# A change to a kernel

A Trainium2 kernel in raw Bass. Each change is traced through the code before it is run; then its result is given, and at the end why.

## The inputs

From the reference program:

~~~python
D_MODEL = 1024
BATCH = 1
SEQ = 512
DEPTH = 1
CHUNK = 64
BAND_CHUNKS = 9
ATTN_HEADS = 8
HEAD_DIM = 64
ATTN_WIDTH = ATTN_HEADS * HEAD_DIM
POOL_WINDOWS = (2, 4, 8, 16)
POOL_GROUPS = len(POOL_WINDOWS)
POOL_WIDTH = D_MODEL // 2
POOL_GROUP_DIM = POOL_WIDTH // POOL_GROUPS
MAX_REL_DIST = 256
N_REL = 2 * MAX_REL_DIST + 1
D_FF = 2816
CONV_WIDTH = 3
N_BRANCH = 2
IN_WIDTH = 3 * ATTN_WIDTH + POOL_WIDTH + N_BRANCH * D_MODEL
EPS = 1e-6
D_MIX = D_MODEL
D_PLE = 256
DA = D_MIX // 2
HA = 4
DA_V = DA // HA
DA_QK = DA_V // 2
DB = D_MIX - DA
HB = 16
DB_H = DB // HB
D_IN = 3 * DA + 3 * DB
GRID_W = 64
WIN_R = 8
WIN_C = 16
Q_COLS = 16
K_COLS = 32
ROPE_THETA = 10000.0
Q_BLOCK = 128
NEG = -1e30
N_GROUPS = 4
EXPERTS_PER_GROUP = 8
N_EXPERTS = N_GROUPS * EXPERTS_PER_GROUP
TOP_K = 2
D_EXPERT = 512
MOE_BLOCK = 128
_drawn_inputs = setup_inputs
def setup_inputs(seed=0):
    out = dict(first_inputs(seed))
    for name, value in second_inputs(seed + 1).items():
        if name != "x":
            out[name + "_2"] = value
    return out
def setup_inputs(seed=0):
    import zlib
    import numpy as np
    out = dict(_drawn_inputs(seed))
    spreads = {}
    factors = {'b_gate': 7.363,
     'rel_bias': 3.162,
     'conv_b': 3.314,
     'g_mix_2': 3.873,
     'g_qa_2': 4.955,
     'g_ka_2': 4.646,
     'lam_q1_2': 3.019,
     'g_sub_2': 5.012,
     'g_qb_2': 8.0,
     'g_kb_2': 8.0,
     'rpb_2': 5.716,
     'g_ffn_2': 3.219,
     'g_plg_2': 32.985,
     'g_ple_2': 35.725}
    for name, (base, spread) in spreads.items():
        noise = np.random.default_rng([zlib.crc32(name.encode()), seed]).standard_normal(out[name].shape)
        drawn = base * np.exp(spread * noise) if base else spread * noise
        out[name] = __import__('jax').numpy.asarray(drawn.astype(out[name].dtype))
    for name, factor in factors.items():
        out[name] = (out[name] * factor).astype(out[name].dtype)
    return out
~~~

## The kernel

This version passes the check below. Parts that the changes do not touch are left out, as marked.

~~~python
import itertools
from collections import deque
from contextlib import ExitStack
import numpy as np
import concourse.bass as bass
from concourse import mybir
F32 = mybir.dt.float32
F32R = mybir.dt.float32r
I32 = mybir.dt.int32
ACT = mybir.ActivationFunctionType
ALU = mybir.AluOpType
AX = mybir.AxisListType.X
NTOK, D = 512, 1024
TT, KD = 4, 8
UNIT = 2048
# ... lines 16 to 52 left out
for _n, _w in (("ident", 128), ("eps", 1), ("tri", 128), ("ones", 128), ("iota", 64), ("thr", 8), ("cnt", 64),
# ... lines 54 to 89 left out
class Psum:
    def __init__(self):
        self.filled, self.emptied, self.at, self.turn = [0] * 8, [0] * 8, {}, 0
    def put(self, key, banks=range(8), counted=True):
        b = banks[self.turn % len(banks)]
        self.turn += 1
        self.at[key] = (b, self.filled[b], self.emptied[b])
        self.filled[b] += counted
        self.emptied[b] += 1
class Steps:
    def __init__(self, sem):
        self.sem, self.n = sem, 0
    def mark(self, ins):
        ins.then_inc(self.sem, 1)
        self.n += 1
def build(nc, x_d, wd, w1_d, w3_d, w2_d, cols_d, rows_d, cst_d, wr_d, wpg_d, pT_d, tb_d, nb_d, out_d):
    with ExitStack() as ctx:
        def sb(name, shape, dt=F32):
            return ctx.enter_context(nc.sbuf_tensor(name, shape, dt))
        def sem(name):
            return ctx.enter_context(nc.semaphore(name))
# ... lines 111 to 127 left out
        HTH, HTL = overlay("HTH", HT0, KD, NTOK), overlay("HTL", HT0 + 4096, KD, NTOK)
# ... lines 129 to 134 left out
        S = overlay("S", A0 + 8192, TT, 4 * C)
# ... lines 136 to 144 left out
        M = sb("M", [128, M_SZ])
# ... lines 146 to 155 left out
        ident = con("ident")
# ... lines 157 to 166 left out
        def region(o, *shape):
            return mem(R0 + o, *shape)
# ... lines 169 to 186 left out
        act_own, dve_own, pool_own = (Steps(sem(n)) for n in ("act_own", "dve_own", "pool_own"))
        n_sqrt, n_scaled, n_hi, n_keep_hi, n_keep_lo, n_gained, n_root = (
            sem(n) for n in ("n_sqrt", "n_scaled", "n_hi", "n_keep_hi", "n_keep_lo", "n_gained", "n_root"))
        r_sq, r_sqrt, r_y, xadd = (sem(n) for n in ("r_sq", "r_sqrt", "r_y", "xadd"))
        d_gain_first, d_gain, one_set = sem("d_gain_first"), sem("d_gain"), sem("one_set")
        u_zero, pooled, mix_hi = sem("u_zero"), sem("pooled"), sem("mix_hi")
        a_exp, a_norm, a_pv, ya_hi = (sem(n) for n in ("a_exp", "a_norm", "a_pv", "ya_hi"))
        mixed, mt_hi, mt_lo = sem("mixed"), sem("mt_hi"), sem("mt_lo")
        f_c1, f_gelu, f_prod, f_hi, f_lo = (sem(n) for n in ("f_c1", "f_gelu", "f_prod", "f_hi", "f_lo"))
# ... lines 196 to 203 stand in the diff
        m_s, m_sw, m_yh = sem("m_s"), sem("m_sw"), sem("m_yh")
        pl_row, pl_sum, pl_sqrt, d_pn, d_xs = (sem(n) for n in ("pl_row", "pl_sum", "pl_sqrt", "d_pn", "d_xs"))
        d_ple = [sem(f"d_ple{t}") for t in range(TT)]
        ple_d = nc.dram_tensor("ple_raw", (NTOK, D), F32).ap()
        xs_d = nc.dram_tensor("xs_parts", (2, 128, TT, D), F32).ap()
        g_sig, g_sum = sem("g_sig"), sem("g_sum")
        ps = Psum()
# ... lines 211 to 236 left out
        for i in range(len(ATT) + 3):
# ... lines 238 to 250 left out
            if i >= 3 and (i - 3) % 8 == 0:
                ps.put(("ao", (i - 3) // 8), [4 + 2 * ((i - 3) // 8 % 2)], counted=False)
# ... lines 253 to 307 left out
        for i in range(len(DIF) + 3):
# ... lines 309 to 319 left out
            if i >= 3 and (i - 3) % 4 == 0:
                ps.put(("do", (i - 3) // 4), [6 + (i - 3) // 4 % 2], counted=False)
            if i in OA_EARLY:
                ps.put(("oa", OA_EARLY[i]), [4 + OA_EARLY[i]])
            if i == NBR_FROM:
                for hp in range(2):
                    ps.put(("ns", 0, hp), [1 + hp])
        NBR = [(hg, j) for hg in range(4) for j in range(4)]
        OA_AT = {0: 2, 2: 3}
        VJ_AT = {0: range(0, 4), 1: range(4, 8)}
        VJ_FIRST, VJ_ACT, VJ_DVE = (0, 1), {0: (4, 5, 6)}, {0: (2,), 2: (3, 7)}
        O2A_IN = ((4, 5), (6, 7), (8, 9), (11, 12), (14, 15), (16, 16), (17, 17), (18, 18))
        O2A_PARTS, O2A_SUM = {}, {}
        for n, steps in enumerate(O2A_IN):
            for low, i in enumerate(steps):
# ... lines 335 to 341 stand in the diff
                for hp in range(2):
                    ps.put(("ns", i, hp), [NBR_BANKS["ns"][hp]])
            for v in VJ_AT.get(i, ()):
                ps.put(("vj", v), [NBR_BANKS["vj"][v]])
            if i in OA_AT:
                ps.put(("oa", OA_AT[i]), [NBR_BANKS["oa"][OA_AT[i]]])
            for t, h, low in O2A_PARTS.get(i, ()):
# ... lines 349 to 355 stand in the diff
        out2_banks = [1, 2, 6, 0, 5, 3, 4, 7]
        for t in range(TT):
            for h in range(2):
                ps.put(("o2", t, h), [out2_banks[2 * t + h]])
        for t in range(TT):
            for h in range(2):
# ... lines 362 to 417 left out
        def claim(e, key):
            b, _, emptied = ps.at[key]
            if emptied:
                e.wait_ge(out_of[b], emptied)
            return bank[b], full[b]
# ... lines 423 to 426 left out
        def held(key):
            b = ps.at[key][0]
            return bank[b], out_of[b]
        def fills_of(key):
            return full[ps.at[key][0]]
        def taken(e, key):
            b, _, n = ps.at[key]
            e.wait_ge(out_of[b], n + 1)
# ... lines 435 to 489 left out
        for g, (_, u) in enumerate(QK):
# ... lines 491 to 521 left out
        def split_act(e, n):
            hi, _ = split_bufs(n)
            unit_ready(e, n)
            e.activation(hi[:, :], slots[slot_of[n]], ACT.Copy).then_inc(split_hi_done, 1)
        def split_dve(e, n):
            hi, lo = split_bufs(n)
            e.wait_ge(split_hi_done, split_index(n) + 1)
            e.tensor_tensor(lo[:, :], slots[slot_of[n]], hi[:, :], ALU.subtract).then_inc(split_lo_done, 1)
# ... lines 530 to 536 left out
        def parts(key, k):
            hi, lo = split_bufs(unit[key])
            return (v[:, :].rearrange("p (k n) -> p k n", k=k) for v in (hi, lo))
        FACC = region(6144, 4, 1024)
        XNT = area(8192, 8, 512)
        NORM_XS = ([region(8256 + 1024 * i, 1024) for i in range(4)], [region(1024 * i, 1024) for i in range(2)],
                   [FACC[:, t, :] for t in range(TT)], [*(region(o, 1024) for o in (5120, 8192, 9216)), rowb[:, :]],
                   [area(15360 + 1024 * i, 1024) for i in range(3)])
        GAIN = (region(4096, 1024), region(4096, 1024), region(12288, 1024), region(12288, 1024), rowb)
# ... lines 546 to 553 left out
        def load_gain(e, R):
            o = BIG[GAIN_OF[R]]
            e.dma_start(GAIN[R][:, :], rows_d[:, o:o + D].to_broadcast([128, D])).then_inc(d_gain if R else d_gain_first, 16)
        def norm_act(e, R, t, s):
# ... lines 558 to 573 left out
            if s == 3 and R != 3:
                for h in range(2):
                    b, _ = filled(e, ("n", R, t, h))
                    e.activation(HTH[ht_place(t, h)], b[:, :].rearrange("p (k n) -> p k n", k=4), ACT.Copy).then_inc(n_hi, 1)
            if s == 3 and R == 3:
                b, empties = filled(e, ("n", 3, t, 0))
                e.activation(XNT[ht_place(t, 0)], b[:, :].rearrange("p (k n) -> p k n", k=4), ACT.Copy).then_inc(empties, 1)
        def norm_dve(e, R, t, s):
            ss, sq, r = NORM_ST[R][t]
            if s == 1:
                e.wait_ge(n_sqrt, 4 * R + t + 1)
                dve_own.mark(e.reciprocal(r, sq))
# ... lines 586 to 591 left out
            if s == 4 and R != 3:
                for h in range(2):
                    b, empties = held(("n", R, t, h))
                    e.wait_ge(n_hi, 2 * (NORM_N[R] + t) + h + 1)
                    e.tensor_tensor(HTL[ht_place(t, h)], b[:, :].rearrange("p (k n) -> p k n", k=4), HTH[ht_place(t, h)],
                                    ALU.subtract).then_inc(empties, 1)
# ... lines 598 to 600 left out
        def keep_act(e, t):
            e.wait_ge(n_scaled, 4 * 3 + t + 1)
            filled(e, ("o2a", 3, 1))
            e.activation(XSH[:, t, :], norm_xs(3, t), ACT.Copy).then_inc(n_keep_hi, 1)
        def keep_dve(e, t):
# ... lines 606 to 608 left out
            e.tensor_tensor(XSL[:, t, :], norm_xs(3, t), XSH[:, t, :], ALU.subtract).then_inc(n_keep_lo, 1)
        def norm_pe(e, R, t):
            if R != 4:
                e.wait_ge(n_scaled, 4 * R + t + 1)
            for h in range(2):
# ... lines 614 to 616 left out
                for k in range(4):
                    at = (4 * h + k) * 128
                    m = e.transpose(b[:, k * 128:(k + 1) * 128], norm_xs(R, t)[:, at:at + 128], ident)
# ... lines 620 to 676 left out
        def gemm3_T(e, key, n0, out, fills, hi, lo, k0=0):
# ... lines 678 to 737 left out
        def evac_act(e, dst, key, scale=None):
            b, empties = filled(e, key)
            e.activation(dst, b[:, :], ACT.Copy, **({} if scale is None else {"scale": scale})).then_inc(empties, 1)
# ... lines 741 to 766 left out
        def load_row(e, name):
            o = BIG[name]
            e.dma_start(rowb[:, :], rows_d[:, o:o + D].to_broadcast([128, D])).then_inc(d_rowb, 16)
        def first_loads_pool(e):
# ... lines 771 to 774 left out
            e.dma_start(rows[:, :], rows_d[:, 3072:3072 + NROWS].to_broadcast([128, NROWS])).then_inc(d_rows, 16)
# ... lines 776 to 779 left out
            e.dma_start(PL_GAIN, rows_d[:, o:o + D].to_broadcast([128, D])).then_inc(d_pT, 16)
# ... lines 781 to 910 left out
        ATT_ST = [[stat() for _ in range(3)] for _ in ATT]
# ... lines 912 to 972 left out
        def att_act(e):
            e.wait_ge(split_lo_done, NS)
            for i in range(len(ATT) + 3):
                if i < len(ATT):
                    nk = 128 * (ATT[i][1] + 1)
                    nm, rs, rr = ATT_ST[i]
# ... lines 979 to 981 left out
                    e.activation(P_BUF[i % 3][:, 0:nk], SC[i % 2][:, 0:nk], ACT.Exp, scale=-1.0, bias=nm,
                                 accum_out=rs).then_inc(a_exp, 1)
                if 2 <= i <= len(ATT) + 1:
# ... lines 985 to 989 left out
                    e.activation(PT_BUF[j % 3][:, 0:nk], b[:, 0:nk], ACT.Copy).then_inc(empties, 1)
                if i in YA_AT:
                    hp = YA_AT[i]
                    e.wait_ge(a_pv, 8 * hp + 8)
                    e.activation(ya[0][hp], held(("ao", hp))[0][:, :], ACT.Copy).then_inc(ya_hi, 1)
# ... lines 995 to 1000 left out
                if i in MIX_AT:
                    g = MIX_AT[i]
                    b, _ = filled(e, ("mix", g))
                    e.activation(yb[0][g], b[:, :], ACT.Copy, scale=col("pool_scale", g)).then_inc(mix_hi, 1)
        def att_dve(e):
            for i in range(len(ATT) + 3):
                if i < len(ATT):
                    h, qt = ATT[i]
                    nk = 128 * (qt + 1)
                    nm, rs, rr = ATT_ST[i]
# ... lines 1011 to 1016 left out
                if 1 <= i <= len(ATT):
                    j = i - 1
                    nk = 128 * (ATT[j][1] + 1)
                    nm, rs, rr = ATT_ST[j]
# ... lines 1021 to 1023 left out
                    e.tensor_scalar(P_BUF[j % 3][:, 0:nk], P_BUF[j % 3][:, 0:nk], rr, None, ALU.mult).then_inc(a_norm, 1)
                if i in YA_AT:
# ... lines 1026 to 1028 left out
                    e.tensor_tensor(ya[1][hp], b[:, :], ya[0][hp], ALU.subtract).then_inc(empties, 1)
# ... lines 1030 to 1035 left out
                if i in MIX_AT:
# ... lines 1037 to 1039 left out
                    e.scalar_tensor_tensor(out=yb[1][g], in0=b[:, :], scalar=col("pool_scale", g), in1=yb[0][g],
                                           op0=ALU.mult, op1=ALU.subtract).then_inc(empties, 1)
        def att_pool(e):
# ... lines 1043 to 1048 left out
            for g in range(4):
# ... lines 1050 to 1053 left out
                cur, lo, w = U[:, g, :], 0, 2 << g
# ... lines 1055 to 1067 left out
                e.tensor_tensor(pl, pl, U[:, g, 16:528], ALU.subtract).then_inc(pooled, 1)
# ... lines 1069 to 1076 left out
        def gate_pe(e):
            for i in range(4):
                split_ready(e, ("ap", i))
                for q, y in enumerate((ya, yb)):
# ... lines 1081 to 1083 left out
                    for j in range(2):
                        if i == q == 0:
                            y_pe(e, j, bank[ps.at["y", 0, 0, j][0]], [3]).then_inc(fills_of(("y", 0, 0, j)), 1)
# ... lines 1087 to 1094 left out
        def gate_act(e):
# ... lines 1096 to 1100 left out
            for i in range(4):
                if i:
                    next_split_act(e, ("ap", i))
                for q, name in enumerate(("ga", "gb")):
# ... lines 1105 to 1115 left out
                    if i == 3 and q == 0:
                        filled(e, ("y", 3, 1, 1))
                        for n in range(4):
                            e.wait_ge(mixed, n + 1)
                            e.activation(MIXH[:, n, :], MT[:, n, :], ACT.Copy).then_inc(mt_hi, 1)
            for n in range(4, 8):
                e.wait_ge(mixed, n + 1)
                filled(e, ("g", 3, 1, 1))
                e.activation(HTH[:, n, :], MT[:, n, :], ACT.Copy).then_inc(mt_hi, 1)
# ... lines 1125 to 1127 left out
        def mix_tok(e, key, j, t, out):
            wh, wl = parts(key, 4)
            for k in range(4):
                hi, lo = mix_parts(4 * j + k)
# ... lines 1132 to 1141 left out
        def gate_dve(e):
            next_split_dve(e, ("ga", 0))
            e.wait_ge(a_pv, len(ATT))
            for i in range(4):
                if i:
                    next_split_dve(e, ("ap", i))
                for q, name in enumerate(("ga", "gb")):
# ... lines 1149 to 1157 left out
                    if i == 3 and q == 0:
                        for n in range(4):
                            e.wait_ge(mt_hi, n + 1)
                            e.tensor_tensor(MIXL[:, n, :], MT[:, n, :], MIXH[:, n, :], ALU.subtract).then_inc(mt_lo, 1)
            for n in range(4, 8):
                e.wait_ge(mt_hi, n + 1)
                e.tensor_tensor(HTL[:, n, :], MT[:, n, :], HTH[:, n, :], ALU.subtract).then_inc(mt_lo, 1)
# ... lines 1165 to 1286 left out
        def high_act(e, n):
# ... lines 1288 to 1290 left out
            e.activation(AH[:, n % NATILE, :], ZG[n % 4], ACT.Copy).then_inc(f_hi, 1)
# ... lines 1292 to 1334 left out
        def ffn_pool(e):
            for n in range(NTILE):
# ... lines 1337 to 1340 left out
                e.tensor_tensor(AL[:, n % NATILE, :], ZG[n % 4], AH[:, n % NATILE, :], ALU.subtract).then_inc(f_lo, 1)
# ... lines 1342 to 1478 left out
        def qk_scale_dve(e, x):
# ... lines 1480 to 1487 left out
            e.tensor_tensor(QN[x % 5].rearrange("p (h d) -> p h d", h=8), b[:, :].rearrange("p (h d) -> p h d", h=8),
                            r.unsqueeze(2).to_broadcast([128, 8, 64]), ALU.mult).then_inc(empties, 1)
# ... lines 1490 to 1507 left out
        def woven_pe(e, key, j):
            if j == 0:
                claim(e, key)
            b, fills = held(key)[0], fills_of(key)
# ... lines 1512 to 1523 left out
        def woven_act(e, key):
# ... lines 1525 to 1535 left out
            e.activation(qb_place(G, t), b[:, :], ACT.Copy).then_inc(empties, 1)
# ... lines 1537 to 1542 left out
        def vb_act(e, key):
            for dst, src, last, empties in vb_parts(e, key):
                a = e.activation(dst, src, ACT.Copy)
# ... lines 1546 to 1562 left out
        def qb_scale_dve(e, G):
            ss, sq, r = QB_ST[G - 2]
            e.wait_ge(h_sqrt, 8 + G - 1)
            dve_own.mark(e.reciprocal(r, sq))
            e.wait_ge(dve_own.sem, dve_own.n)
            for t in range(TT):
                taken(e, ("h", G, t))
                q3 = qb_place(G, t).rearrange("p (h d) -> p h d", h=16)
                e.tensor_tensor(q3, q3, r[:, 16 * t:16 * t + 16].unsqueeze(2).to_broadcast([128, 16, 32]), ALU.mult).then_inc(h_qn, 1)
        OR = region(10240, 4, 512)
# ... lines 1573 to 1575 left out
        QM = [region(2048 * i, 4, 512) for i in range(2)]
# ... lines 1577 to 1579 left out
        DIF_ST = [[stat(2), stat(2), stat(3)] for _ in DIF]
        OA_ST = [stat(16) for _ in range(3)]
        gs_, exp_one = stat(), stat()
        def load_nb(e, hg):
            e.dma_start(NB[hg % 2], nb_d[hg, :, :].rearrange("p (h j k) -> p h j k", h=4, j=3)).then_inc(d_nb[hg % 2], 16)
# ... lines 1585 to 1587 left out
        def spread(e, hg):
            for hh in range(4):
                src = qbT[32 * hh:32 * hh + 32, hg, :].rearrange("p (r j c) -> p j r c", j=4, c=16)
                dst = QM[hg % 2][32 * hh:32 * hh + 32, hh, :].rearrange("p (j r c) -> p j r c", j=4, c=16)
                e.tensor_copy(dst, src).then_inc(q_spread, 1)
            e.wait_ge(q_spread, 4 * hg + 4)
        def dif_pool(e):
# ... lines 1595 to 1598 left out
            for hg in range(2):
                pool_own.mark(e.memset(QM[hg], 0.0))
                e.wait_ge(pool_own.sem, pool_own.n)
                spread(e, hg)
        def dif_pe(e):
            for i in range(len(DIF) + 3):
# ... lines 1605 to 1615 left out
                if 2 <= i <= len(DIF) + 1:
                    b, fills = claim(e, ("dt", i - 2))
                    e.wait_ge(d_w, i - 1)
                    for k in range(4):
                        m = e.transpose(b[:, k * 128:(k + 1) * 128], E1[(i - 2) % 3][:, k * 128:(k + 1) * 128], ident)
# ... lines 1621 to 1626 left out
                if i >= 3:
# ... lines 1628 to 1634 left out
                    for k in range(4):
                        m = e.matmul(held(("do", h))[0][:, qt * 128:(qt + 1) * 128], WT[(i - 3) % 3][:, k * 128:(k + 1) * 128],
# ... lines 1637 to 1642 left out
        def oa_pe(e, h):
            b, fills = claim(e, ("oa", h))
            e.wait_ge(o_norm, h + 1)
            for t in range(TT):
                m = e.transpose(b[:, t * 128:(t + 1) * 128], OR[:, t, h * 128:(h + 1) * 128], ident)
# ... lines 1648 to 1653 left out
        def oa_scale_dve(e, n, hs):
# ... lines 1655 to 1657 left out
            dve_own.mark(e.reciprocal(r[:, at], sd[:, at]))
# ... lines 1659 to 1661 left out
            for h in hs:
                o3 = OR[:, :, h * 128:(h + 1) * 128]
                e.tensor_tensor(o3, o3, r[:, 4 * h:4 * h + 4].unsqueeze(2).to_broadcast([128, 4, 128]), ALU.mult).then_inc(o_norm, 1)
        def oa_hi_act(e, h):
            b, _ = filled(e, ("oa", h))
# ... lines 1667 to 1669 left out
            e.activation(HTH[:, h, :], b[:, :], ACT.Copy, scale=gs_).then_inc(o_hi, 1)
        def oa_lo_dve(e, h):
            b, empties = held(("oa", h))
            e.wait_ge(o_hi, h + 1)
            e.scalar_tensor_tensor(out=HTL[:, h, :], in0=b[:, :], scalar=gs_, in1=HTH[:, h, :], op0=ALU.mult,
                                   op1=ALU.subtract).then_inc(empties, 1)
        def dif_act(e):
# ... lines 1677 to 1679 left out
            for i in range(len(DIF) + 3):
                if i == 5:
                    next_split_act(e, ("in2", SPLIT_AT[i]))
                if i < len(DIF):
                    nm, rs, rr = DIF_ST[i]
                    for s, E in enumerate((E1, E2)):
# ... lines 1686 to 1690 left out
                        b, empties = held(("ds", i, s))
                        e.activation(E[i % 3], b[:, :], ACT.Exp, bias=nm[:, s:s + 1], accum_out=rs[:, s:s + 1]).then_inc(empties, 1)
                if 2 <= i <= len(DIF) + 1:
                    if i >= 5:
                        e.wait_ge(d_pv, i - 4)
                    evac_act(e, WT[(i - 2) % 3], ("dt", i - 2))
# ... lines 1697 to 1708 left out
                if i >= 3 and DIF[i - 3][1] == 3:
# ... lines 1710 to 1712 left out
                    e.activation(SQ[1], held(("do", h))[0][:, :], ACT.Square).then_inc(o_sq, 1)
                if i == 16:
                    oa_root_act(e, (0, 1, 2))
                if i == 18:
                    for v in VJ_FIRST:
                        evac_act(e, Vj[:, v, :], ("vj", v))
# ... lines 1719 to 1722 left out
        def dif_dve(e):
# ... lines 1724 to 1727 left out
            dve_own.mark(e.tensor_tensor(lam[:, 4:5], lam[:, 2:3], lam[:, 3:4], ALU.subtract))
# ... lines 1729 to 1731 left out
            for i in range(len(DIF) + 3):
                if i == 18:
                    nbr_score_dve(e, 0)
                if i < len(DIF):
                    nm, rs, rr = DIF_ST[i]
# ... lines 1737 to 1739 left out
                if 1 <= i <= len(DIF):
                    j = i - 1
                    nm, rs, rr = DIF_ST[j]
                    taken(e, ("ds", j, 0))
                    taken(e, ("ds", j, 1))
                    dve_own.mark(e.reciprocal(rr[:, 0:2], rs))
                    e.wait_ge(dve_own.sem, dve_own.n)
                    dve_own.mark(e.tensor_tensor(rr[:, 2:3], rr[:, 1:2], lam[:, 5:6], ALU.mult))
                    e.wait_ge(dve_own.sem, dve_own.n)
                    dve_own.mark(e.tensor_scalar(E2[j % 3], E2[j % 3], rr[:, 2:3], None, ALU.mult))
                    e.wait_ge(dve_own.sem, dve_own.n)
                    e.scalar_tensor_tensor(out=E1[j % 3], in0=E1[j % 3], scalar=rr[:, 0:1], in1=E2[j % 3], op0=ALU.mult,
                                           op1=ALU.subtract).then_inc(d_w, 1)
# ... lines 1753 to 1763 left out
                if i >= 3 and DIF[i - 3][1] == 3:
                    h = DIF[i - 3][0]
                    e.wait_ge(o_sq, h + 1)
                    b, empties = held(("do", h))
# ... lines 1768 to 1771 left out
                if i == 18:
                    oa_scale_dve(e, 1, (3,))
                if i in OA_EARLY:
                    oa_lo_dve(e, OA_EARLY[i])
        N_SC = [region(12288, 4, 256), region(4096, 4, 256)]
        N_P = [rowb[:, :].rearrange("p (a b) -> p a b", a=4), region(5120, 4, 256), mem(3 * UNIT + 1024, 4, 256)]
# ... lines 1778 to 1784 stand in the diff
            load_dense(e, NDENSE - 2)
            for hg in (2, 3):
                for hp in range(2):
                    taken(e, ("ns", 4 * hg - 5, hp))
                load_nb(e, hg)
            load_dense(e, NDENSE - 1)
        def nbr_pool(e):
            for hg in (2, 3):
                for hp in range(2):
                    filled(e, ("ns", 4 * hg - 5, hp))
                spread(e, hg)
        def nbr_scores_pe(e, i):
            hg, j = NBR[i]
            e.wait_ge(q_spread, 4 * hg + 4)
            if i == 0:
                for t in range(TT):
                    taken(e, ("ht", 3, t))
            both = [claim(e, ("ns", i, hp)) for hp in range(2)]
            for s in range(2):
                for hp, (b, fills) in enumerate(both):
                    half = slice(64 * hp, 64 * hp + 64)
                    m = e.matmul(b[:, s * 256:s * 256 + 256], QM[hg % 2][half, 2 * hp + s, 128 * j:128 * j + 128],
# ... lines 1807 to 1812 stand in the diff
                    nbr_scores_pe(e, i)
                for v in VJ_AT.get(i, ()):
                    b, fills = claim(e, ("vj", v))
                    if v == 0:
                        for f in range(4):
                            taken(e, ("vb", f))
                    for f in range(4):
                        m = e.transpose(b[:, f * 128:(f + 1) * 128], vbJ[:, f, v // 2, v % 2 * 128:(v % 2 + 1) * 128], ident)
# ... lines 1821 to 1823 left out
                for t, h, low in O2A_PARTS.get(i, ()):
                    if low:
                        split_ready(e, ("out2", 2 * h))
                        gemm_rows_part(e, ("out2", 2 * h), t, held(("o2a", t, h))[0], 1).then_inc(fills_of(("o2a", t, h)), 1)
                    else:
                        if t == h == 0:
                            for f in range(4):
# ... lines 1831 to 1838 stand in the diff
                            m = e.transpose(b[:, g * 128:(g + 1) * 128], N_P[(i - 2) % 3][:, g, half * 128:(half + 1) * 128],
                                            ident)
                        m.then_inc(fills, 1)
                if i >= 3:
                    hg, j = NBR[i - 3]
                    if i == 3:
                        for v in range(8):
                            taken(e, ("vj", v))
                    if j == 0:
                        claim(e, ("no", hg))
                    taken(e, ("nt", i - 3, 0))
                    taken(e, ("nt", i - 3, 1))
                    for half in range(2):
                        for g in range(4):
                            m = e.matmul(held(("no", hg))[0][32 * g:32 * g + 32, j * 128:(j + 1) * 128],
                                         Vj[:, 2 * j + half, hg * 128 + 32 * g:hg * 128 + 32 * g + 32],
                                         N_PT[(i - 3) % 2][:, 4 * half + g, :], start=(half == 0), stop=(half == 1),
                                         tile_position=(0, 32 * g))
                    m.then_inc(n_pv, 1)
        O2_SPLIT = {2: 0, 12: 2, 15: 1, 16: 3}
        def nbr_exp_act(e, i):
            nm, rs, rr = NBR_ST[i]
            if i >= 3:
                filled(e, ("nt", i - 3, 1))
            for g in range(4):
# ... lines 1864 to 1869 stand in the diff
                if i < len(NBR):
                    nbr_exp_act(e, i)
                if i in OA_AT:
# ... lines 1873 to 1886 stand in the diff
                        e.wait_ge(n_pv, j - 1)
                    for half in range(2):
                        b, empties = filled(e, ("nt", j, half))
                        e.activation(N_PT[j % 2][:, 4 * half:4 * half + 4, :], b[:, :].rearrange("p (g q) -> p g q", g=4),
                                     ACT.Copy).then_inc(empties, 1)
                if i in O2_SPLIT:
                    filled(e, {2: ("vj", 7), 12: ("ns", 11, 1), 15: ("o2a", 3, 0), 16: ("ns", 11, 1)}[i])
                    if i >= 12:
                        for hp in range(2):
                            taken(e, ("ns", 11, hp))
# ... lines 1897 to 1902 stand in the diff
            jt = (0, 1, 1, 2)[j]
            e.wait_ge(d_nb[hg % 2], 16 * (hg // 2 + 1))
            if i >= 2:
                e.wait_ge(n_exp, 4 * (i - 1))
            for hh in range(4):
                b, empties = filled(e, ("ns", i, hh // 2))
                n = e.tensor_tensor_reduce(N_SC[i % 2][:, hh, :], b[:, hh % 2 * 256:hh % 2 * 256 + 256], NB[hg % 2][:, hh, jt, :],
# ... lines 1910 to 1912 left out
        def nbr_dve(e):
            for i in range(len(NBR) + 3):
                if 0 < i < len(NBR):
                    nbr_score_dve(e, i)
                for v in VJ_DVE.get(i, ()):
                    evac_dve(e, Vj[:, v, :], ("vj", v))
                if i == 2:
# ... lines 1920 to 1930 stand in the diff
                    split_dve(e, unit["out2", O2_SPLIT[i - 1]])
                if i in O2A_SUM:
# ... lines 1933 to 1952 stand in the diff
                    gemm3_rows(e, ("out2", 2 * h + 1), 4, t, b, range(4) if t else [3]).then_inc(fills, 1)
                if t == 2:
                    norm_pe(e, 3, 0)
            norm_pe(e, 3, 1)
            norm_pe(e, 3, 2)
            for t in range(2):
# ... lines 1959 to 1973 left out
        def out2_dve(e):
# ... lines 1975 to 1977 left out
            for t, s in ((0, 0), (0, 1), (1, 0), (1, 1), (0, 3), (0, "keep"), (2, 0), (2, 1), (1, 3), (1, "keep"), (3, 0), (2, 3),
                         (3, 1), (3, 3), (2, "keep"), (3, "keep")):
                if s == "keep":
                    keep_dve(e, t)
                    continue
                if s == 0:
                    for h in range(2):
# ... lines 1985 to 1991 stand in the diff
                filled(e, ("n", 3, 3, h))
            e.wait_ge(n_keep_lo, TT)
            o = BIG["ple"]
            e.dma_start(rowb[:, :], rows_d[:, o:o + D].to_broadcast([128, D])).then_inc(d_rowb, 16)
            for i, x in enumerate((XSH, XSL)):
                e.dma_start(xs_d[i], x[:, :, :].bitcast(F32)).then_inc(d_xs, 16)
        def expert_loads(e):
            for n in range(NDENSE + 1, len(keys)):
                before = slot_after[n]
                if before == "nbr":
                    taken(e, ("ns", len(NBR) - 1, 1))
                    e.wait_ge(n_exp, 4 * len(NBR))
                    e.wait_ge(n_pv, len(NBR))
# ... lines 2005 to 2034 left out
        def per_token(a, n):
            return a.unsqueeze(2).to_broadcast([128, 4, n])
# ... lines 2037 to 2052 left out
        def route_pe(e):
            b, fills = claim(e, "rlt")
            for t in range(TT):
                taken(e, ("rl", t))
                m = e.transpose(b[:, t * 36:(t + 1) * 36], LT[0:36, t * 128:(t + 1) * 128], ident[0:36, 0:36])
# ... lines 2058 to 2068 left out
        def route_act(e):
            for t in range(TT):
                b, empties = filled(e, ("rl", t))
                e.activation(LT[0:36, t * 128:(t + 1) * 128], b[0:36, 0:128], ACT.Copy).then_inc(empties, 1)
# ... lines 2073 to 2077 left out
        def first_max(e, src, n, mx, t, mn, oh):
# ... lines 2079 to 2082 left out
            dve_own.mark(e.scalar_tensor_tensor(out=t, in0=t, scalar=-100.0, in1=iota[:, 0:n].unsqueeze(1).to_broadcast([128, 4, n]),
# ... lines 2084 to 2089 left out
        def route_dve(e):
# ... lines 2091 to 2094 left out
            for t in range(TT):
                c = e.tensor_tensor(by_group(prod, t), L[:, t, 4:36].rearrange("p (g e) -> p g e", g=4),
                                    goh[:, t, :].unsqueeze(2).to_broadcast([128, 4, 8]), ALU.mult)
# ... lines 2098 to 2109 left out
            for t in range(TT):
                c = e.tensor_tensor(by_group(SEL, t), s8[:, t, :].unsqueeze(1).to_broadcast([128, 4, 8]),
                                    goh[:, t, :].unsqueeze(2).to_broadcast([128, 4, 8]), ALU.mult)
# ... lines 2113 to 2121 left out
            e.tensor_tensor(ge_, GL, per_token(gm, 4), ALU.subtract).then_inc(rt_wexp_in, 1)
            e.tensor_tensor(df, m2, m1, ALU.subtract).then_inc(rt_wexp_in, 1)
# ... lines 2124 to 2141 left out
        def weights_dve(e):
# ... lines 2143 to 2145 left out
            dve_own.mark(e.reciprocal(gg, gs))
# ... lines 2147 to 2149 left out
            dve_own.mark(e.reciprocal(wa, wa))
# ... lines 2151 to 2160 left out
            for t in range(TT):
                c = e.tensor_tensor(by_group(W32, t), w8[:, t, :].unsqueeze(1).to_broadcast([128, 4, 8]),
                                    goh[:, t, :].unsqueeze(2).to_broadcast([128, 4, 8]), ALU.mult)
# ... lines 2164 to 2179 left out
        def moe_pe(e):
            for what, *at in MOE:
                if what == "gx":
                    gather_pe(e, *at)
                if what == "gs":
# ... lines 2185 to 2187 left out
                    for t in range(TT):
                        m = e.transpose(b[:, t * 128:(t + 1) * 128], Sw[:, t, p % 2 * 128:(p % 2 + 1) * 128], ident)
# ... lines 2190 to 2192 left out
                if what == "tu":
# ... lines 2194 to 2196 left out
                    for k in range(4):
                        m = e.transpose(b[:, k * 128:(k + 1) * 128], HD[p % 2][:, k * 128:(k + 1) * 128], ident)
# ... lines 2199 to 2218 left out
        def up_pe(e, w, p, kh):
# ... lines 2220 to 2224 left out
            else:
                b, fills = bank[ps.at[f"h{w}", p][0]], fills_of((f"h{w}", p))
# ... lines 2227 to 2234 left out
        def down_pe(e, p, kh):
# ... lines 2236 to 2242 left out
            for k, h in [(0, 0), (1, 0), (0, 1), (1, 1)] if (p, kh) == (NPAIR - 1, 1) else [(0, 0), (0, 1), (1, 0), (1, 1)]:
# ... lines 2244 to 2248 left out
                if kh == 1 and k == 1:
                    m.then_inc(fills_of(("y2", p, h)), 1)
# ... lines 2251 to 2278 left out
        def ple_act(e, t, h):
# ... lines 2280 to 2288 left out
            e.activation(STAGE[t][:, h * 512:(h + 1) * 512], b[:, :], ACT.Copy).then_inc(empties, 1)
# ... lines 2290 to 2302 left out
        def moe_act(e):
            for what, *at in MOE:
                if what == "gx":
# ... lines 2306 to 2309 left out
                    e.activation(XET[g % 2][:, 2 * kp:2 * kp + 2, :].rearrange("p k n -> p (k n)"), b[:, :],
                                 ACT.Copy).then_inc(empties, 1)
# ... lines 2312 to 2319 left out
                if what == "down" and at[1] == 1:
# ... lines 2321 to 2324 left out
                    for h in range(2):
                        b, _ = filled(e, ("y2", p, h))
                        e.activation(YH[p % 3][:, h * 512:(h + 1) * 512], b[:, :], ACT.Copy, scale=WC[p]).then_inc(m_yh, 1)
        def moe_dve(e):
            for what, *at in MOE:
# ... lines 2330 to 2358 left out
                if what == "down" and at[1] == 1:
                    p = at[0]
                    for h in range(2):
# ... lines 2362 to 2364 left out
                        e.scalar_tensor_tensor(out=YL[p % 3][cut], in0=b[:, :], scalar=WC[p], in1=YH[p % 3][cut], op0=ALU.mult,
                                               op1=ALU.subtract).then_inc(empties, 1)
# ... lines 2367 to 2409 left out
        def end_pe(e):
            first, second = range(4), range(4, 8)
            for what, t in END:
# ... lines 2413 to 2428 left out
                if what == "c1":
                    split_ready(e, ("plg", 1))
                    gate_part(e, out[:, :], 0, t, second, HTH, 1, stop=True).then_inc(fills, 1)
            split_ready(e, ("plg", 3))
            for n, t, o, w in OUT[TT:]:
# ... lines 2434 to 2437 left out
                gate_part(e, b[:, 0:w], n, t, range(KD), HTH, 1, stop=True, cs=cs).then_inc(fills, 1)
# ... lines 2439 to 2463 left out
        def end_dve(e):
# ... lines 2465 to 2491 left out
            for t in range(TT):
                e.wait_ge(n_sqrt, 4 * 4 + t + 1)
                e.reciprocal(NORM_ST[4][t][2], NORM_ST[4][t][1]).then_inc(n_root, 1)
# ... lines 2495 to 2591 left out
def overflow(nc, sem, nex_i, w_d, gate_d, mem, area, X, xs_d, XS, S, RK, W32, PN, pn_r, gain, junk, norm_st, eps, iota, bank, ident, out_d,
# ... lines 2593 to 2599 left out
        sem(n) for n in ("o_init", "o_back", "o_load", "o_own", "o_sel", "o_gath", "o_xe", "o_hid", "o_silu", "o_hd", "o_turn", "o_hT",
                         "o_second", "o_y", "o_scat", "o_add"))
# ... lines 2602 to 2612 left out
    def round_dve(e):
# ... lines 2614 to 2628 left out
        e.tensor_tensor(Sw, S[:, :, :], wc.unsqueeze(2).to_broadcast([128, 4, C]), ALU.mult).then_inc(o_sel, 1)
# ... lines 2630 to 2642 left out
    def round_act(e):
# ... lines 2644 to 2647 left out
        e.activation(SwT[0:C, :], bank[1][0:C, :], ACT.Copy).then_inc(o_xe, 1)
# ... lines 2649 to 2683 left out
    def again():
# ... lines 2685 to 2690 left out
        with nc.Block() as block:
# ... lines 2692 to 2712 left out
            def _(e):
                for t in range(TT):
                    ss, sq, r = norm_st[t]
                    e.wait_ge(a_sqrt, t + 1)
                    e.reciprocal(r, sq).then_inc(a_rec, 1)
# ... lines 2718 to 2886 left out
~~~

## The check

Each version is built for the chip and then run in the instruction-level simulator with its race detector on. The run must end, and the outputs must be finite and agree with the reference within bounds. A version can fail by a data race, a semaphore race, a deadlock, NaN or inf, wrong values, a read of memory that it has not written, or a refusal by the build. The simulator fills memory that was never written with NaN and refuses most reads of bytes that still belong to an earlier tile.

## Change 1, to the kernel above

~~~diff
--- before.py
+++ after.py
@@ -196,8 +196,8 @@
         h_sq, h_ms, h_sqrt, h_rope, h_qn = (sem(n) for n in ("h_sq", "h_ms", "h_sqrt", "h_rope", "h_qn"))
         gains_set, pl_sq, lam_dot, lam_exp = sem("gains_set"), sem("pl_sq"), sem("lam_dot"), sem("lam_exp")
         d_mx, d_w, d_pv = sem("d_mx"), sem("d_w"), sem("d_pv")
-        q_spread, n_exp, n_norm, n_pv, no_hi = (
-            sem(n) for n in ("q_spread", "n_exp", "n_norm", "n_pv", "no_hi"))
+        q_spread, n_exp, n_recip, n_pv, no_hi, no_lo = (
+            sem(n) for n in ("q_spread", "n_exp", "n_recip", "n_pv", "no_hi", "no_lo"))
         o_sq, o_ms, o_sqrt, o_norm, o_hi = (sem(n) for n in ("o_sq", "o_ms", "o_sqrt", "o_norm", "o_hi"))
         rt_sel, rt_pre, rt_wexp_in, rt_wexp, rt_w32, rt_done = (
             sem(n) for n in ("rt_sel", "rt_pre", "rt_wexp_in", "rt_wexp", "rt_w32", "rt_done"))
@@ -335,7 +335,7 @@
                 O2A_PARTS.setdefault(i, []).append((n % 4, n // 4, low))
             O2A_SUM[steps[1]] = (n % 4, n // 4)
         nt_turn = itertools.cycle((0, 5, 3))
-        NBR_BANKS = {"vj": (4, 0, 3, 6, 4, 0, 5, 3), "oa": {2: 7, 3: 4}, "ns": (1, 2), "nt": ((0, 5), (3, 7)),
+        NBR_BANKS = {"vj": (4, 0, 3, 6, 4, 0, 5, 3), "oa": {2: 7, 3: 4}, "ns": (1, 2), "nt": ((0, 5), (3, 4)),
                      "o2a": (4, 4, 4, 4, 4, 1, 2, 4)}
         for i in range(len(NBR) + 3):
             if 0 < i < len(NBR):
@@ -349,7 +349,8 @@
                 if not low:
                     ps.put(("o2a", t, h), [NBR_BANKS["o2a"][t + 4 * h]])
             if i >= 3 and (i - 3) % 4 == 0:
-                ps.put(("no", (i - 3) // 4), [6 + (i - 3) // 4 % 2], counted=False)
+                ps.put(("no", (i - 3) // 4), [6], counted=False)
+                ps.put(("nr", (i - 3) // 4), [7])
             if 2 <= i <= len(NBR) + 1:
                 for half in range(2):
                     ps.put(("nt", i - 2, half), [NBR_BANKS["nt"][i - 2][half] if i < 4 else next(nt_turn)])
@@ -1778,7 +1779,6 @@
         N_PT = [spare[:, 0:D].rearrange("p (a b) -> p a b", a=8), region(10240, 8, 128)]
         NBR_ST = [[stat(4) for _ in range(3)] for _ in NBR]
         k4 = kbT.rearrange("p f (r c) -> p f r c", c=64)
-        catR = [v[:, :, :].rearrange("p f (r c) -> p f r c", c=64) for v in (HTH, HTL)]
         def nbr_sp(e):
             taken(e, ("do", 3))
             load_nb(e, 1)
@@ -1807,6 +1807,16 @@
                                  k4[half, hg, :, KB[j]:KB[j] + 32], start=True, stop=True)
                     if s:
                         m.then_inc(fills, 1)
+        def nbr_recip_pe(e, i):
+            hg, j = NBR[i]
+            rr = NBR_ST[i][2]
+            b, fills = claim(e, ("nr", hg)) if j == 0 else (held(("nr", hg))[0], fills_of(("nr", hg)))
+            e.wait_ge(n_recip, i + 1)
+            for g in range(4):
+                m = e.matmul(b[32 * g:32 * g + 32, j * 128:(j + 1) * 128], rr[:, g:g + 1].to_broadcast([128, 32]), ident,
+                             start=True, stop=True, tile_position=(0, 32 * g))
+            if j == 3:
+                m.then_inc(fills, 1)
         def nbr_pe(e):
             for i in range(len(NBR) + 3):
                 if 0 < i < len(NBR):
@@ -1831,8 +1841,10 @@
                                 taken(e, ("oa", f))
                         high_ready(e, ("out2", 2 * h))
                         gemm_rows_part(e, ("out2", 2 * h), t, claim(e, ("o2a", t, h))[0], 0)
+                if i >= 3:
+                    nbr_recip_pe(e, i - 3)
                 if 2 <= i <= len(NBR) + 1:
-                    e.wait_ge(n_norm, i - 1)
+                    e.wait_ge(n_exp, 4 * (i - 1))
                     for half in range(2):
                         b, fills = claim(e, ("nt", i - 2, half))
                         for g in range(4):
@@ -1864,6 +1876,13 @@
                 taken(e, ("ns", i, g // 2))
                 e.activation(N_P[i % 3][:, g, :], N_SC[i % 2][:, g, :], ACT.Exp, scale=-1.0, bias=nm[:, g:g + 1],
                              accum_out=rs[:, g:g + 1]).then_inc(n_exp, 1)
+        N_RS, N_NO = region(11264, 512), region(11776, 512)
+        def no_hi_act(e, hg):
+            taken(e, ("no", hg))
+            e.activation(HTH[:, 4 + hg, :], N_NO, ACT.Copy).then_inc(no_hi, 1)
+        def no_lo_dve(e, hg):
+            e.wait_ge(no_hi, hg + 1)
+            e.tensor_tensor(HTL[:, 4 + hg, :], N_NO, HTH[:, 4 + hg, :], ALU.subtract).then_inc(no_lo, 1)
         def nbr_act(e):
             taken(e, ("do", 3))
             for i in range(len(NBR) + 3):
@@ -1873,14 +1892,10 @@
                     oa_hi_act(e, OA_AT[i])
                 for v in VJ_ACT.get(i, ()):
                     evac_act(e, Vj[:, v, :], ("vj", v))
+                if i >= 4 and NBR[i - 4][1] == 3:
+                    no_hi_act(e, NBR[i - 4][0])
                 if i >= 3 and NBR[i - 3][1] == 3:
-                    hg = NBR[i - 3][0]
-                    e.wait_ge(n_pv, i - 2)
-                    for jj in range(4):
-                        b, _ = held(("no", hg))
-                        e.activation(catR[0][:, 4 + hg, :, 16 * jj:16 * jj + 16],
-                                     b[:, jj * 128:(jj + 1) * 128].rearrange("p (r c) -> p r c", c=16),
-                                     ACT.Copy).then_inc(no_hi, 1)
+                    evac_act(e, N_RS, ("nr", NBR[i - 3][0]))
                 if 2 <= i <= len(NBR) + 1:
                     j = i - 2
                     if j >= 2:
@@ -1897,6 +1912,7 @@
                     if i == 16:
                         e.wait_ge(q_spread, 16)
                     split_act(e, unit["out2", O2_SPLIT[i]])
+            no_hi_act(e, 3)
         def nbr_score_dve(e, i):
             hg, j = NBR[i]
             nm, rs, rr = NBR_ST[i]
@@ -1920,11 +1936,10 @@
                     oa_lo_dve(e, OA_AT[0])
                 if 1 <= i <= len(NBR):
                     nm, rs, rr = NBR_ST[i - 1]
-                    P = N_P[(i - 1) % 3]
                     e.wait_ge(n_exp, 4 * i)
-                    dve_own.mark(e.reciprocal(rr, rs))
-                    e.wait_ge(dve_own.sem, dve_own.n)
-                    e.tensor_tensor(P, P, rr.unsqueeze(2).to_broadcast([128, 4, 256]), ALU.mult).then_inc(n_norm, 1)
+                    e.reciprocal(rr, rs).then_inc(n_recip, 1)
+                if i >= 4 and NBR[i - 4][1] == 3:
+                    no_lo_dve(e, NBR[i - 4][0])
                 if i == 2:
                     oa_lo_dve(e, OA_AT[2])
                 if i - 1 in O2_SPLIT:
@@ -1933,20 +1948,19 @@
                     out2_add(e, "o2a", *O2A_SUM[i])
                 if i >= 3 and NBR[i - 3][1] == 3:
                     hg = NBR[i - 3][0]
-                    e.wait_ge(no_hi, 4 * hg + 4)
-                    for jj in range(4):
-                        b, empties = held(("no", hg))
-                        hi, lo = (v[:, 4 + hg, :, 16 * jj:16 * jj + 16] for v in catR)
-                        o = e.tensor_tensor(lo, b[:, jj * 128:(jj + 1) * 128].rearrange("p (r c) -> p r c", c=16), hi,
-                                            ALU.subtract)
-                    o.then_inc(empties, 1)
+                    taken(e, ("nr", hg))
+                    e.wait_ge(n_pv, i - 2)
+                    by_row = lambda v: v.rearrange("p (j r c) -> p j r c", j=4, c=16)
+                    b, empties = held(("no", hg))
+                    e.tensor_tensor(N_NO.rearrange("p (r j c) -> p j r c", j=4, c=16), by_row(b[:, :]), by_row(N_RS),
+                                    ALU.mult).then_inc(empties, 1)
+            no_lo_dve(e, 3)
         def out2_pe(e):
-            for hg in range(3):
-                taken(e, ("no", hg))
+            e.wait_ge(no_lo, 3)
             for h in range(2):
                 split_ready(e, ("out2", 2 * h + 1))
                 gemm3_rows(e, ("out2", 2 * h + 1), 4, 0, claim(e, ("o2", 0, h))[0], range(3))
-            taken(e, ("no", 3))
+            e.wait_ge(no_lo, 4)
             for t in range(TT):
                 for h in range(2):
                     b, fills = claim(e, ("o2", t, h)) if t else (bank[ps.at["o2", 0, h][0]], fills_of(("o2", 0, h)))
@@ -1985,7 +1999,7 @@
                         out2_add(e, "o2", t, h)
                 norm_dve(e, 3, t, s)
         def out2_pool(e):
-            taken(e, ("no", 3))
+            e.wait_ge(no_lo, 4)
             e.wait_ge(n_pv, len(NBR))
             load_gain(e, 3)
             for h in range(2):
~~~

### Trace

1. The diff, in order.
- Semaphores: `n_norm` becomes `n_recip`, and `no_lo` is new.
- `NBR_BANKS["nt"]`: the second pair goes from (3, 7) to (3, 4).
- `("no", hg)` no longer alternates between banks 6 and 7 but is always in bank 6, and a new counted key `("nr", hg)` sits in bank 7.
- `catR` is removed.
- `nbr_recip_pe` is new: `rr` broadcast times `ident` into `nr`.
- `nbr_pe` calls it for i-3, and the transposes wait on `n_exp` instead of `n_norm`.
- `N_RS` and `N_NO` are new at region 11264 and 11776, with `no_hi_act` and `no_lo_dve`.
- ACT evacuates `nr` at i = 6, 10, 14, 18 and makes the high half one step later, the last after the loop.
- DVE makes only the reciprocal, later multiplies `no` by `N_RS` into `N_NO`, then takes the low half.
- `out2_pe` and `out2_pool` wait on `no_lo`.

2. Is the algebra kept? Before, P was scaled by 1/rowsum per query and head before the transpose. Now the unscaled P goes through `Vj` and the output is scaled. `nbr_recip_pe` gives out[32g+m, 128j+q] = sum over p of rr[p,g]·ident[p,q] = rr[q,g]. That matches the `no` layout, where partitions 32g..32g+31 are head g and columns 128j+q are queries. The exponent has its row extreme subtracted through `bias=nm`, so the unscaled values do not grow. The algebra holds.

3. Is the column order kept? Old: `catR` put psum column 128j+16r+c at token 64r+16j+c. New: `by_row` views bank 6 and `N_RS` as j, r, c, and the output view `"p (r j c) -> p j r c"` with j=4, c=16 gives steps 16, 64, 1. Token 64r+16j+c again. Shapes are [128,4,8,16] on all three operands. The one PSUM input is `b`, which suits the rule of the Trainium skill's "PSUM — Partial Sum Buffer" that a VectorE instruction takes at most one.

4. Bank 4 by hand. Fills: vj 0 (i=0), vj 4 (i=1), oa 3 (i=2), nt(1,1) (i=3), o2a(0,0) (claimed i=4). The host puts in that order. Can PE hang at i=3 on oa 3? DVE at i=2 runs score 2, the vj copies, a reciprocal needing `n_exp` 8 (ACT i=1), then `oa_lo_dve(3)`, which needs ACT's `oa_hi_act(3)` at i=2. None needs PE trip 3. nt(1,1) is emptied by ACT at i=3 (j=1), before PE's i=4 claim must pass. No cycle.

5. Bank 7: oa 2 (i=0), then nr 0..3, then o2(3,1). `claim(e, ("nr", hg))` at j=0 waits for the previous empties; j=1..3 only write. The fill rises once, at j=3, matching one counted put. ACT's `evac_act` reads after it and empties once. Each quadrant's groups are single matmuls with `start=True`, so cleared bits cost no partial sum, and matmuls complete in program order by the same page. Every column 0..511 on all 128 partitions is written before ACT reads.

6. Bank 6 now holds all four `no` groups. For hg=0, PV runs at i=3..6 and `n_pv` reaches 4. DVE at i=6 waits `n_pv` >= i-2 = 4, multiplies, and empties. PE's claim of no 1 at i=7 waits for that. Could this cycle? The DVE trip needs nr 0 evacuated (ACT i=6), which needs PE's recip 3 at i=6, which needs `n_recip` 4, reached at DVE i=4. ACT i=6 first runs exp 6, needing score 6 from early in DVE i=6. `n_pv` 4 needs nt(3) copied at ACT i=5. All lie behind.

7. Trip 7: ACT runs exp 7 after DVE score 7, then `no_hi_act(0)` with `taken(("no",0))` from the DVE multiply at i=6. DVE runs score 7, the reciprocal needing `n_exp` 28 (exp 6), then `no_lo_dve(0)` needing `no_hi` 1. ACT reaches that without anything DVE issues after score 7. The last trip: at i=18 PE runs recip 15 with `n_recip` 16 from DVE i=16, then PV 15. ACT evacuates nr 3, leaves the loop, and waits for DVE's multiply. DVE waits `n_pv` 16, multiplies, then waits `no_hi` 4. It ends.

8. P without the DVE pass: does PE read finished bytes? Transposes of i-2 wait `n_exp` >= 4(i-1): at i=2, 4, which is block 0's four heads; at i=17, 64. ACT rewrites `N_P[i % 3]` after `filled(nt, i-3, 1)`. The removed DVE read needs no ordering. `rs` is complete at `n_exp` 4i before the reciprocal, and PE reads `rr` after `n_recip` >= i+1.

9. `N_RS` and `N_NO` cover 11264..12287. `OR` covers 10240..12287, so do they destroy it? The last `OR` reads are the transposes for oa 2 and oa 3, issued by i=2. `N_RS` is first written at ACT i=6 after the nr fill, a later matmul on PE. `N_NO` comes later still. `N_PT[1]` ends at 11264 and `N_SC[0]` begins at 12288, so neither touches. `NB` placement is left out.

10. Reuse of the two buffers. `N_RS` for hg 1 is written at ACT i=10; its hg 0 reader is DVE's multiply, whose empties `no_hi_act(0)` awaited at ACT i=7. `N_NO` is rewritten at DVE i=10; ACT's read is covered by `no_hi` 1, awaited in `no_lo_dve(0)`. The DVE write then read of `N_NO` is a same-engine hazard: "VectorE: DVE Perf Modes" in the Trainium skill warns the drain is no fence. The wait on `no_hi` closes it, since ACT waited for the multiply's completion.

11. Readers after the phase. `out2_pe` reads HTH and HTL chunks 4..6 after `no_lo` 3 and chunk 7 after 4; each low half implies its high half. `out2_pool` overwrites `N_SC[0]` by `load_gain(e, 3)` after `no_lo` 4, which follows all exponentials. o2(1,0) in bank 6 and o2(3,1) in bank 7 claim behind the multiply and evacuation. `n_exp`, `n_recip`, `no_hi` and `no_lo` each have one incrementing engine, so no wait has mixed sources.

12. Legality: the new matmul has K=128, M=32, N=128 and output partitions 32g with `tile_position=(0, 32 * g)`, the form the PV matmuls use. Its stationary operand has step 0; the Trainium skill does not say that this is refused. Its partition dimension stays dim 0. The multiply's output has three free dimensions; "DVE: scalar operands, raw-bit mode, write accounting and state across instructions" describes the tensor-tensor layout as three 3-D patterns, and both inputs merge to fewer. One more semaphore is allocated; the total is not visible.

13. Weighing: no printed access lacks an order and no cycle appears. The riskiest new access is DVE's rewrite and reread of `N_NO`, closed by `e.wait_ge(no_hi, hg + 1)` with `taken(e, ("no", hg))` behind it. What remains is the builder's view of the broadcast stationary operand. The forecast is that the check passes.

Verdict before the run: it passes the check (chance of passing: 84 in 100).

### Result

The version failed with a data race.

~~~text
RaceCondition: Single-core race (core 0)
WRITE(M) without proper synchronization with prior op READ(M) which is DVE instruction #817, but this WRITE is only synchronized with DVE instructions through #814. The current op is SDMA packets on HWDGE queue of SP (qSPDynamicHW) engines 0,1,2,3,4,5,6,7,8,9,10,11,12,13,14,15 (#90 on engine 0).
Prior Instruction I-4472 : DVE TensorTensor wait:S[n_pv]>=16 out=[dt.float32@M_set+40448:[[47168, 128], [16, 4], [64, 8], [1, 16]]] in=[dt.float32@bank6_set:[[512, 128], [1, 512]], dt.float32@M_set+39936:[[47168, 128], [1, 512]]] op=AluOpType.mult  update:S[out_of6]++1
Current Instruction I-229 :  SP DMACopy wait:S[n_pv]>=16 out=[dt.float32@M_set+38912:[[47168, 128], [1, 2048]]] in=[dt.float32@in_w3_set:[[2048, 128], [1, 2048]]] queue=qSPDynamicHW mode=Copy oob_is_err=True cce_op=AluOpType.bypass single_packet=False ant_dge_precooked=True  update:S[w_ready9]+=16
~~~

## Trying a fix

The prior operation is the last DVE multiply: `bank6` times `N_RS` at M+39936, written to `N_NO` at M+40448. With `N_RS` at region 11264, R0 is 28672. The current operation, SP's load of w3, writes M+38912 to 40959, which is region 10240 to 12287: all of `N_PT[1]`, `N_RS` and `N_NO`.

Both operations wait only for `n_pv` 16, so nothing orders the load after the multiply. In `expert_loads` the "nbr" waits cover `ns`, `n_exp` and `n_pv`, enough before the change added `N_RS, N_NO = region(11264, 512), region(11776, 512)`.

The load must also follow ACT's read and the final `no_lo_dve(3)`. Waiting for bank 6's emptying would cover the multiply alone; `no_lo` 4 covers all three. `out2_pool` already waits for it.

~~~diff
--- before.py
+++ after.py
@@ -2016,4 +2016,5 @@
                     taken(e, ("ns", len(NBR) - 1, 1))
                     e.wait_ge(n_exp, 4 * len(NBR))
+                    e.wait_ge(no_lo, 4)
                     e.wait_ge(n_pv, len(NBR))
                 elif before == "out2":
~~~

`no_lo` 4 follows `no_hi` 4, which follows the multiply's emptying of bank 6, so every use of `N_RS` and `N_NO` precedes the load. The fourth increment is the last, so the count is reachable and exact. SP already stood behind `n_pv` 16, and the printed tail on ACT and DVE needs no later SP load, so a deadlock is unlikely. A left-out reader or another slot overwritten early, hidden behind the first message, remains the main risk. Chance of passing: 85 in 100.

The patched version passed the check.

The run bears out the missing order. That the load comes from the "nbr" branch rested on the left-out `slot_after`; the load's `wait:S[n_pv]>=16` in the message agrees with it, while the passing run shows only that the load stands behind the added wait in SP's order. The patched version was not run on a chip. The patch cures the fault and gives up the "nbr" loads' overlap with the last multiply and split. "Both operations wait only for `n_pv` 16" is false: DVE also has `taken(e, ("nr", hg))`, and SP waits for `ns` and `n_exp`.

## Why change 1 failed

The waits before an overwrite protect a buffer only if, taken together, they are passed after the buffer's last use. Before the change, `n_pv` was enough for this range, because the last printed reader there was PE, through `N_PT[1]`.

A chip is exposed too (not run). The deciding rule comes from the code and message. The Trainium skill's "DMA: Bandwidth & Descriptors" says waits happen on the issuing sequencer, so after its wait the DMA may overwrite values that the multiply or the split still needs.

The trace in hindsight. Step 9 asked only what had used region 11264 to 12287 earlier (`OR`) and what lay beside it. It never asked who writes it next. Step 11, on what follows the phase, looked at `out2_pe` and `out2_pool` and skipped `expert_loads`, whose printed branch reads `e.wait_ge(n_exp, 4 * len(NBR))` and `e.wait_ge(n_pv, len(NBR))`.

Those waits show weight loads taking over memory of this phase when scores, exponentials and PV end. With `UNIT = 2048`, 10240 to 12287 is exactly one unit long, a hint that a load could reclaim it whole.

Step 13's "no printed access lacks an order" is therefore false, and its choice of the `N_NO` rewrite as riskiest missed the last trip's handover. Step 10's order for reusing the two buffers within the phase holds; the patched version adds the order at its end.

To carry over. When a change adds scratch buffers in a region that later loads reclaim, list the waits of those loads and check that together they cover the last use of each new buffer on every engine, especially a use released by the same semaphore value as the load.
